# Prologue of the encoder block: staging of the first scale weights of the adaLN modulation, their DMA semaphores, and the order of the first PE work

A Trainium2 kernel in raw Bass, reviewed for correctness before it was run.

## The reference

~~~python
import jax, jax.numpy as jnp
from jax import lax
import numpy as np
D_MODEL = 2048
BATCH = 1
SEQ = 512
DEPTH = 1
GRID_W = 64
ROPE_THETA = 10000.0
Q_BLOCK = 128
RMS_EPS = 1e-6
MLA_HEADS = 8
MLA_Q_RANK = 512
MLA_KV_RANK = 256
MLA_NOPE_DIM = 128
MLA_ROPE_DIM = 64
MLA_V_DIM = 128
GQA_HEADS = 8
GQA_KV_HEADS = 2
GQA_HEAD_DIM = 128
GQA_GROUP = GQA_HEADS // GQA_KV_HEADS
N_EXPERTS = 16
EC_CAPACITY = 2
EXPERT_FF = 1024
IN_WIDTHS = (
    MLA_Q_RANK,
    MLA_KV_RANK,
    MLA_ROPE_DIM,
    GQA_HEADS * GQA_HEAD_DIM,
    GQA_KV_HEADS * GQA_HEAD_DIM,
    GQA_KV_HEADS * GQA_HEAD_DIM,
    D_MODEL,
    D_MODEL,
)
IN_COLS = sum(IN_WIDTHS)
IN_SPLITS = tuple(int(s) for s in np.cumsum(IN_WIDTHS)[:-1])
kernel_name = "hybrid_mla_gqa_axial_ec_moe_encoder"
def _rmsnorm(x, g):
    xf = x.astype(jnp.float32)
    y = xf * lax.rsqrt(jnp.mean(xf * xf, axis=-1, keepdims=True) + RMS_EPS)
    return (y * g.astype(jnp.float32)).astype(x.dtype)
def _rope_angles(pos, dim):
    half = dim // 2
    freqs = ROPE_THETA ** (-jnp.arange(half, dtype=jnp.float32) / half)
    return pos.astype(jnp.float32)[:, None] * freqs[None, :]
def _rope(x, ang):
    cos = jnp.cos(ang).astype(x.dtype)
    sin = jnp.sin(ang).astype(x.dtype)
    x1, x2 = jnp.split(x, 2, axis=-1)
    return jnp.concatenate([x1 * cos - x2 * sin, x1 * sin + x2 * cos], axis=-1)
def _axial_rope(x, ang_row, ang_col):
    xr, xc = jnp.split(x, 2, axis=-1)
    return jnp.concatenate([_rope(xr, ang_row), _rope(xc, ang_col)], axis=-1)
def _query_blocks(q):
    *lead, s, d = q.shape
    qb = q.reshape(*lead, s // Q_BLOCK, Q_BLOCK, d)
    return jnp.moveaxis(qb, -3, 0)
def _merge_blocks(ob):
    ob = jnp.moveaxis(ob, 0, -3)
    return ob.reshape(*ob.shape[:-3], -1, ob.shape[-1])
def _mla_attention(qn, qr, kn, kr, v):
    scale = (MLA_NOPE_DIM + MLA_ROPE_DIM) ** -0.5
    def block(args):
        qn_b, qr_b = args
        s = (jnp.einsum('bhqd,bhkd->bhqk', qn_b, kn, preferred_element_type=jnp.float32)
             + jnp.einsum('bhqr,bkr->bhqk', qr_b, kr, preferred_element_type=jnp.float32)) * scale
        p = jax.nn.softmax(s, axis=-1).astype(v.dtype)
        return jnp.einsum('bhqk,bhkd->bhqd', p, v)
    return _merge_blocks(lax.map(block, (_query_blocks(qn), _query_blocks(qr))))
def _gqa_attention(q, k, v):
    scale = GQA_HEAD_DIM ** -0.5
    def block(q_b):
        s = jnp.einsum('bngqd,bnkd->bngqk', q_b, k, preferred_element_type=jnp.float32) * scale
        p = jax.nn.softmax(s, axis=-1).astype(v.dtype)
        return jnp.einsum('bngqk,bnkd->bngqd', p, v)
    return _merge_blocks(lax.map(block, _query_blocks(q)))
def _expert_choice_ffn(h, w_router, w_e_gate, w_e_up, w_e_down):
    b, s, d = h.shape
    cap = EC_CAPACITY * s // N_EXPERTS
    logits = jnp.einsum('bsd,de->bse', h, w_router, preferred_element_type=jnp.float32)
    aff = jax.nn.softmax(logits, axis=-1)
    vals, idx = lax.top_k(jnp.swapaxes(aff, 1, 2), cap)
    xg = jax.vmap(lambda hb, ib: hb[ib])(h, idx)
    a = jnp.einsum('becd,edf->becf', xg, w_e_gate)
    u = jnp.einsum('becd,edf->becf', xg, w_e_up)
    y = jnp.einsum('becf,efd->becd', jax.nn.silu(a) * u, w_e_down)
    y = y * vals.astype(y.dtype)[..., None]
    return jax.vmap(lambda ib, yb: jnp.zeros((s, d), yb.dtype).at[ib.reshape(-1)].add(yb.reshape(-1, d)))(idx, y)
def _layer(x, c, w_ada, b_ada, g_mix, w_in, g_cq, g_ckv, w_uq, w_ukv, g_qn, g_kn,
           w_br_a, w_br_b, w_out, g_ffn, w_router, w_e_gate, w_e_up, w_e_down,
           ang_1d, ang_row, ang_col):
    b, s, d = x.shape
    mod = jnp.einsum('bd,de->be', jax.nn.silu(c), w_ada) + b_ada
    sh1, sc1, gt1, sh2, sc2, gt2 = jnp.split(mod[:, None, :], 6, axis=-1)
    h = _rmsnorm(x, g_mix) * (1 + sc1) + sh1
    z = h @ w_in
    cq, ckv, kr, qg, kg, vg, gate_a, gate_b = jnp.split(z, IN_SPLITS, axis=-1)
    q = (_rmsnorm(cq, g_cq) @ w_uq).reshape(b, s, MLA_HEADS, MLA_NOPE_DIM + MLA_ROPE_DIM)
    q = q.transpose(0, 2, 1, 3)
    qn, qr = q[..., :MLA_NOPE_DIM], _rope(q[..., MLA_NOPE_DIM:], ang_1d)
    kv = (_rmsnorm(ckv, g_ckv) @ w_ukv).reshape(b, s, MLA_HEADS, MLA_NOPE_DIM + MLA_V_DIM)
    kv = kv.transpose(0, 2, 1, 3)
    kn, va = kv[..., :MLA_NOPE_DIM], kv[..., MLA_NOPE_DIM:]
    kr = _rope(kr, ang_1d)
    o_a = _mla_attention(qn, qr, kn, kr, va)
    o_a = o_a.transpose(0, 2, 1, 3).reshape(b, s, MLA_HEADS * MLA_V_DIM)
    qb = _rmsnorm(qg.reshape(b, s, GQA_HEADS, GQA_HEAD_DIM), g_qn).transpose(0, 2, 1, 3)
    kb = _rmsnorm(kg.reshape(b, s, GQA_KV_HEADS, GQA_HEAD_DIM), g_kn).transpose(0, 2, 1, 3)
    vb = vg.reshape(b, s, GQA_KV_HEADS, GQA_HEAD_DIM).transpose(0, 2, 1, 3)
    qb = _axial_rope(qb, ang_row, ang_col).reshape(b, GQA_KV_HEADS, GQA_GROUP, s, GQA_HEAD_DIM)
    kb = _axial_rope(kb, ang_row, ang_col)
    o_b = _gqa_attention(qb, kb, vb).reshape(b, GQA_HEADS, s, GQA_HEAD_DIM)
    o_b = o_b.transpose(0, 2, 1, 3).reshape(b, s, GQA_HEADS * GQA_HEAD_DIM)
    merged = jax.nn.sigmoid(gate_a) * (o_a @ w_br_a) + jax.nn.sigmoid(gate_b) * (o_b @ w_br_b)
    x = x + gt1 * (merged @ w_out)
    h2 = _rmsnorm(x, g_ffn) * (1 + sc2) + sh2
    x = x + gt2 * _expert_choice_ffn(h2, w_router, w_e_gate, w_e_up, w_e_down)
    return x
def setup_inputs(seed: int = 0) -> dict:
    key = jax.random.key(seed)
    ks = jax.random.split(key, 24)
    f32 = jnp.float32
    L = DEPTH
    def w(k, shape, fan_in):
        return jax.random.normal(k, shape, f32) * (fan_in ** -0.5)
    def gain(k, shape):
        return 1.0 + 0.02 * jax.random.normal(k, shape, f32)
    return {
        "x": jax.random.normal(ks[0], (BATCH, SEQ, D_MODEL), f32),
        "c": jax.random.normal(ks[1], (BATCH, D_MODEL), f32),
        "w_ada": w(ks[2], (L, D_MODEL, 6 * D_MODEL), D_MODEL),
        "b_ada": 0.02 * jax.random.normal(ks[3], (L, 6 * D_MODEL), f32),
        "g_mix": gain(ks[4], (L, D_MODEL)),
        "w_in": w(ks[5], (L, D_MODEL, IN_COLS), D_MODEL),
        "g_cq": gain(ks[6], (L, MLA_Q_RANK)),
        "g_ckv": gain(ks[7], (L, MLA_KV_RANK)),
        "w_uq": w(ks[8], (L, MLA_Q_RANK, MLA_HEADS * (MLA_NOPE_DIM + MLA_ROPE_DIM)), MLA_Q_RANK),
        "w_ukv": w(ks[9], (L, MLA_KV_RANK, MLA_HEADS * (MLA_NOPE_DIM + MLA_V_DIM)), MLA_KV_RANK),
        "g_qn": gain(ks[10], (L, GQA_HEAD_DIM)),
        "g_kn": gain(ks[11], (L, GQA_HEAD_DIM)),
        "w_br_a": w(ks[12], (L, MLA_HEADS * MLA_V_DIM, D_MODEL), MLA_HEADS * MLA_V_DIM),
        "w_br_b": w(ks[13], (L, GQA_HEADS * GQA_HEAD_DIM, D_MODEL), GQA_HEADS * GQA_HEAD_DIM),
        "w_out": w(ks[14], (L, D_MODEL, D_MODEL), D_MODEL),
        "g_ffn": gain(ks[15], (L, D_MODEL)),
        "w_router": w(ks[16], (L, D_MODEL, N_EXPERTS), D_MODEL),
        "w_e_gate": w(ks[17], (L, N_EXPERTS, D_MODEL, EXPERT_FF), D_MODEL),
        "w_e_up": w(ks[18], (L, N_EXPERTS, D_MODEL, EXPERT_FF), D_MODEL),
        "w_e_down": w(ks[19], (L, N_EXPERTS, EXPERT_FF, D_MODEL), EXPERT_FF),
        "g_final": gain(ks[20], (D_MODEL,)),
    }
def reference(x, c, w_ada, b_ada, g_mix, w_in, g_cq, g_ckv, w_uq, w_ukv, g_qn, g_kn,
              w_br_a, w_br_b, w_out, g_ffn, w_router, w_e_gate, w_e_up, w_e_down, g_final):
    s = x.shape[1]
    rows = s // GRID_W
    t = jnp.arange(s)
    row = jnp.repeat(jnp.arange(rows), GRID_W)
    col = jnp.tile(jnp.arange(GRID_W), rows)
    ang_1d = _rope_angles(t, MLA_ROPE_DIM)
    ang_row = _rope_angles(row, GQA_HEAD_DIM // 2)
    ang_col = _rope_angles(col, GQA_HEAD_DIM // 2)
    for l in range(DEPTH):
        x = _layer(x, c, w_ada[l], b_ada[l], g_mix[l], w_in[l], g_cq[l], g_ckv[l], w_uq[l],
                   w_ukv[l], g_qn[l], g_kn[l], w_br_a[l], w_br_b[l], w_out[l], g_ffn[l],
                   w_router[l], w_e_gate[l], w_e_up[l], w_e_down[l], ang_1d, ang_row, ang_col)
    return _rmsnorm(x, g_final)
_drawn_inputs = setup_inputs
def setup_inputs(seed=0):
    import zlib
    import numpy as np
    out = dict(_drawn_inputs(seed))
    spreads = {}
    factors = {'g_mix': 6.085,
     'g_cq': 8.0,
     'g_ckv': 8.0,
     'g_qn': 8.0,
     'g_kn': 7.905,
     'g_ffn': 2.917,
     'g_final': 2.875}
    for name, (base, spread) in spreads.items():
        noise = np.random.default_rng([zlib.crc32(name.encode()), seed]).standard_normal(out[name].shape)
        drawn = base * np.exp(spread * noise) if base else spread * noise
        out[name] = __import__('jax').numpy.asarray(drawn.astype(out[name].dtype))
    for name, factor in factors.items():
        out[name] = (out[name] * factor).astype(out[name].dtype)
    return out
~~~

## The kernel before

This version passed the check below.

Parts that the change does not touch are left out, as marked.

~~~python
import math
from contextlib import ExitStack
import numpy as np
import concourse.bass as bass
from concourse import mybir
P = 128
D = 2048
S = 512
T = S // P
KD = D // P
QR, KVR, ROPE, DH = 512, 256, 64, 128
HM, HG, KVG = 8, 8, 2
LAT = QR + KVR + ROPE
GQ = (HG + 2 * KVG) * DH
NE, FF = 16, 1024
CAP = 2 * S // NE
W = 512
EPS = 1e-6
MLA_SCALE = float(DH + ROPE) ** -0.5
GQA_SCALE = float(DH) ** -0.5
NSTAGE, NSPLIT = 8, 2
ADA_W, NADA = 1024, 4
ADA_BLOCKS = 6 * D // ADA_W
ADA_FIRST = 4
AHEAD = 5
ADA_AT = [(0, 1), (2, 3, 4), (5, 6, 7), (8, 9), (10, 11), (12, 13), (14, 15), ()]
KVW = KVR + ROPE
HALF = (QR + KVW) // 2
NCOR = 3
SC_USES = 32 // NADA + 2
N_Z, N_GATE = 0, 40
N_BR = N_GATE + 64
N_OUT = N_BR + 32
N_EXP = N_OUT + 32
G_Z, G_GATE = 0, 20
G_BR = G_GATE + 32
G_OUT = G_BR + 32
G_EXP = G_OUT + 16
PAIRS = NE // 2
ROWS = 2
KG = KD // ROWS
DJ = ROWS // 2
EC, NSLOT = 6 * KG, 24 // ROWS
USES = EC // NSLOT
C_ID, C_FOLD, C_IOTA, C_QTAB = 0, 128, 192, 256
C_KC, C_KS, C_GC, C_GS, C_TRI, C_END = 768, 896, 1024, 1280, 1536, 1664
def shape_constants():
    half = ROPE // 2
    freqs = (np.float32(10000.0) ** (-np.arange(half, dtype=np.float32) / np.float32(half))).astype(np.float32)
    def tables(pos):
        a = pos.astype(np.float32)[:, None] * freqs[None, :]
        return np.cos(a).astype(np.float32), np.sin(a).astype(np.float32)
    t = np.arange(S)
    c1, s1 = tables(t)
    cr, sr = tables(t // 64)
    cc, sc = tables(t % 64)
    k = np.zeros((P, C_END), np.float32)
    k[:, C_ID:C_ID + P] = np.eye(P)
    k[:, C_FOLD:C_FOLD + 64] = np.concatenate([np.eye(64), np.eye(64)])
    k[:, C_IOTA:C_IOTA + 64] = np.arange(1, 65)[None, :]
    k[:, C_TRI:C_END] = np.triu(np.ones((P, P)))
    k[:, C_QTAB:C_QTAB + S] = np.concatenate([c1.T, c1.T, -s1.T, s1.T])
    def by_tile(a):
        return a.reshape(T, P, -1).transpose(1, 0, 2).reshape(P, -1)
    k[:, C_KC:C_KS] = by_tile(c1)
    k[:, C_KS:C_GC] = by_tile(s1)
    k[:, C_GC:C_GS] = by_tile(np.concatenate([cr, cc], 1))
    k[:, C_GS:C_TRI] = by_tile(np.concatenate([sr, sc], 1))
    return k
def encoder_block(nc, x, c, w_ada, b_ada, g_mix, w_in, g_cq, g_ckv, w_uq, w_ukv, g_qn, g_kn,
                  w_br_a, w_br_b, w_out, g_ffn, w_router, w_e_gate, w_e_up, w_e_down, g_final,
                  consts, sig_gates, out):
    F32, F32R = mybir.dt.float32, mybir.dt.float32r
    ALU, ACT, AX = mybir.AluOpType, mybir.ActivationFunctionType, mybir.AxisListType
    ds = bass.ds
    x_v = x[0].rearrange("(t p) d -> p t d", p=P)
    out_v = out[0].rearrange("(t p) d -> p t d", p=P)
    w_ada_v = w_ada[0].rearrange("(k p) n -> p k n", p=P)
    w_in_v = w_in[0].rearrange("(k p) n -> p k n", p=P)
    w_uq_v = w_uq[0].rearrange("(k p) n -> p k n", p=P)
# ... lines 81 to 91 left out
    with ctx:
        KB = 1024
        sizes = {"ring": 48 * KB, "ada": 20 * KB, "A": 64 * KB, "B": 37 * KB, "C": 32 * KB, "small": 6 * KB + 512}
        arena_at = (nc.sbuf_base + 31) // 32 * 32
        ctx.enter_context(nc.sbuf_tensor("arena", [P, sum(sizes.values()) // 4], F32))
# ... lines 97 to 102 left out
        def at(region, offset, name, shape, dt=F32):
            size = 4 * math.prod(shape[1:])
            assert offset + size <= sizes[region], (name, offset, size)
            return nc.alloc_sbuf_tensor_at(name, shape, dt, offset=base[region] + offset)
        stage = at("ring", 0, "stage", [P, NSTAGE, 2, W])
        w_hi = at("ring", 32 * KB, "w_hi", [P, NSPLIT, 2, W], F32R)
        w_lo = at("ring", 40 * KB, "w_lo", [P, NSPLIT, 2, W], F32R)
        ada_tile = at("ada", 0, "ada_tile", [P, NADA, ADA_W])
        ada_acc = at("ada", 16 * KB, "ada_acc", [P, ADA_W])
        sil32 = at("ada", 16 * KB, "sil32", [P, KD, 32])
        zeros = at("ada", 18 * KB, "zeros", [P, W])
        sh_tile = at("B", 13 * KB, "sh_tile", [P, 4, ADA_W])
        sh_tiles = [sh_tile[:, i, :] for i in range(4)] + [ada_tile[:, i, :] for i in range(NADA)]
        sh_acc = [at("B", (29 + 4 * i) * KB, f"sh_acc{i}", [P, ADA_W]) for i in range(2)]
        sc_rows = at("B", 0, "sc_rows", [P, W])
        wq = at("ada", 0, "wq", [P, 2, 4, 256])
        wkv = at("ada", 8 * KB, "wkv", [P, 2, 2, 256])
        q_stage = at("ada", 0, "q_stage", [P, T, DH])
        k_stage = at("ada", 2 * KB, "k_stage", [P, T, DH])
        cqT = at("ada", 12 * KB, "cqT", [P, 4, S])
        gt_row = at("ada", 0, "gt_row", [P, D])
        sel = at("ada", 8 * KB, "sel", [P, T, 2, CAP])
        selT = at("ada", 10 * KB, "selT", [P, S], F32R)
        h2T = at("ada", 12 * KB, "h2T", [P, 2, S])
        w_rt = at("ada", 16 * KB, "w_rt", [P, KD, NE])
        tri = at("ada", 10 * KB, "tri", [P, P])
        over = at("ada", 10 * KB + 512, "over", [P, T, 2, NE])
        limits = at("ada", 11 * KB, "limits", [NE, 2, P])
        w_rta = at("ada", 18 * KB, "w_rta", [P, KD, NE])
        shiftT = at("ada", 17 * KB, "shiftT", [NE, P])
        shift_row = at("ada", 17 * KB + 512, "shift_row", [P, NE])
        hT_hi = at("A", 0, "hT_hi", [P, KD, S], F32R)
        hT_lo = at("A", 32 * KB, "hT_lo", [P, KD, S], F32R)
        oT_hi = at("A", 0, "oT_hi", [P, KD, S], F32R)
        oT_lo = at("A", 32 * KB, "oT_lo", [P, KD, S], F32R)
        mT_hi = at("A", 0, "mT_hi", [P, KD, S], F32R)
        mT_lo = at("A", 32 * KB, "mT_lo", [P, KD, S], F32R)
        xgT = at("A", 0, "xgT", [P, KD, 2, CAP])
        heT = at("A", 8 * KB, "heT", [P, 8, P])
        sg = at("A", 12 * KB, "sg", [P, 2, W])
        y32 = [at("A", (16 + 2 * i) * KB, f"y32_{i}", [P, W]) for i in range(4)]
        y_lo = [at("A", (16 + 2 * i) * KB, f"y_lo_{i}", [P, W], F32R) for i in range(4)]
        y_hi = [at("A", (24 + 2 * i) * KB, f"y_hi_{i}", [P, W], F32R) for i in range(2)]
        diag1 = [at("A", (16 + 2 * i) * KB, f"diag1_{i}", [P, 4, P]) for i in range(4)]
        affT = at("A", 0, "affT", [64, S // 2])
        work = at("A", KB, "work", [64, 2, S // 2])
        top = at("A", 3 * KB, "top", [64, CAP])
        top_rev = at("A", 3 * KB + 256, "top_rev", [32, CAP])
        top_all = at("A", 3 * KB + 512, "top_all", [32, CAP])
# ... lines 152 to 158 left out
        res = [at("A", 8 * i * KB, f"res{i}", [P, D]) for i in (0, 1, 6, 7)]
        x_sb = at("B", 0, "x_sb", [P, T, D])
        zc = at("B", 0, "zc", [P, T, LAT])
        zg = at("B", 13 * KB, "zg", [P, T, GQ])
# ... lines 163 to 177 left out
        NR = (HG + KVG) * 2 * 32
# ... lines 179 to 199 left out
        def small(name, shape, dt=F32):
            o = small_at[0]
            small_at[0] += (4 * math.prod(shape[1:]) + 31) // 32 * 32
            return at("small", o, name, shape, dt)
        ident = small("ident", [P, P])
        iota = small("iota", [P, 64])
# ... lines 206 to 230 left out
        bank = [ctx.enter_context(nc.psum_tensor(f"bank{i}", [P, W], F32)) for i in range(8)]
        def sem(name):
            return ctx.enter_context(nc.semaphore(name))
        stage_full = [sem(f"stage_full{i}") for i in range(NSTAGE)]
        hi_ready, lo_ready, chunk_used = sem("hi_ready"), sem("lo_ready"), sem("chunk_used")
        acc_done, acc_free = sem("acc_done"), sem("acc_free")
        consts_in, ident_in, rows_in = sem("consts_in"), sem("ident_in"), sem("rows_in")
        x_in = [sem(f"x_in{t}") for t in range(T)]
        cols_done, cols_ready, sigc_ready, siluc_ready = sem("cols_done"), sem("cols_ready"), sem("sigc_ready"), sem("siluc_ready")
        ada_full = [sem(f"ada_full{i}") for i in range(NADA)]
        ada_done, ada_col_done, ada_col_ready = sem("ada_done"), sem("ada_col_done"), sem("ada_col_ready")
        act_seq, dve_seq, pool_seq = sem("act_seq"), sem("dve_seq"), sem("pool_seq")
        a1_ready = sem("a1_ready")
        std_ready, rstd_ready, xn_ready = sem("std_ready"), sem("rstd_ready"), sem("xn_ready")
        xT_done, xT_act, xT_dve = sem("xT_done"), sem("xT_act"), sem("xT_dve")
        h32_ready, hT_hi_ready, hT_lo_ready = sem("h32_ready"), sem("hT_hi_ready"), sem("hT_lo_ready")
        sh_full = [sem(f"sh_full{i}") for i in range(4)]
        sc_used, sc_rows_ready, sc_col_done, sh_done = sem("sc_used"), sem("sc_rows_ready"), sem("sc_col_done"), sem("sh_done")
        cor_full = [sem(f"cor_full{i}") for i in range(NCOR)]
# ... lines 250 to 266 left out
            sem("sq2_seq"), sem("shift_done"), sem("shift_ready"), sem("wrta_ready"), sem("h2T_act"))
        choice_ready, choice_done = sem("choice_ready"), sem("choice_done")
        wr_in, std2_ready, rstd2_ready, xn2_ready = sem("wr_in"), sem("std2_ready"), sem("rstd2_ready"), sem("xn2_ready")
        h2T_done, h2T_ready, logit_done = sem("h2T_done"), sem("h2T_ready"), sem("logit_done")
        lsub_ready, lexp_ready, aff_ready, affT_done = sem("lsub_ready"), sem("lexp_ready"), sem("aff_ready"), sem("affT_done")
        e_full = [sem(f"e_full{i}") for i in range(NSLOT)]
        e_used = sem("e_used")
        sel_ready, selT_done, selT_ready, val_done, val_ready = sem("sel_ready"), sem("selT_done"), sem("selT_ready"), sem("val_done"), sem("val_ready")
        gather_done, xg_ready, sgm_ready, silu_ready, he_ready = (
            sem("gather_done"), sem("xg_ready"), sem("sgm_ready"), sem("silu_ready"), sem("he_ready"))
        tr_done, heT_ready = sem("tr_done"), sem("heT_ready")
        y32_ready, yhi_ready, ylo_ready = sem("y32_ready"), sem("yhi_ready"), sem("ylo_ready")
        scat_done, scat_added = sem("scat_done"), sem("scat_added")
        gf_in, std3_ready, rstd3_ready, res_ready = sem("gf_in"), sem("std3_ready"), sem("rstd3_ready"), sem("res_ready")
        stored = sem("stored")
        def shift_slot(m):
            if m < KD:
                return m % 4, sh_full[m % 4], 16 * (m // 4) + 16
            turn, i = (m - KD) // 8, (m - KD) % 8
            if i < 4:
                return i, sh_full[i], 16 * (KD // 4 + turn) + 16
            return i, ada_full[i - 4], 16 * (SC_USES - 2 + turn) + 16
        block = ctx.enter_context(nc.Block())
        def wait_bank(eng, blk, b, n_end):
            if b < 3:
                eng.wait_ge(acc_done, 3 * blk + b + 1)
            else:
                eng.wait_ge(chunk_used, n_end + NSPLIT)
        @block.sync
        def _(sp):
            def load_chunk(n, c, src):
                sp.wait_ge(lo_ready, n + 1)
                width = src.shape[2]
                sp.dma_start(stage[:, c % NSTAGE, :, 0:width], src).then_inc(stage_full[c % NSTAGE], 16)
            def load_ada(m, k, r):
                sp.wait_ge(ada_done, m + 1)
                sp.dma_start(ada_tile[:, k % NADA, :], w_ada_v[:, k, ds(r * ADA_W, ADA_W)]).then_inc(ada_full[k % NADA], 16)
            for row, n, src in ((32, 16, c[0]), (0, 16, g_mix[0]), (16, 16, g_ffn[0]), (48, 4, g_cq[0]), (52, 2, g_ckv[0])):
                sp.dma_start(prow[row:row + n, :], src.rearrange("(k p) -> k p", p=P)).then_inc(rows_in, 16)
            sp.dma_start(brow[:, :], b_ada[0].rearrange("(k p) -> k p", p=P)).then_inc(rows_in, 16)
            sp.dma_start(ffn_rows[0:KG, :, :], g_ffn[0].rearrange("(k p j) -> k p j", p=P, j=ROWS)).then_inc(rows_in, 16)
            sp.dma_start(ffn_rows[KG:3 * KG, :, :], b_ada[0, 3 * D:5 * D].rearrange("(k p j) -> k p j", p=P, j=ROWS)).then_inc(rows_in, 16)
            sp.dma_start(ident[:, :], consts[:, C_ID:C_FOLD]).then_inc(ident_in, 16)
            for t in range(T):
                sp.dma_start(x_sb[:, t, :], x_v[:, t, :]).then_inc(x_in[t], 16)
            for dst, a, b in ((iota, C_IOTA, C_QTAB), (qtab, C_QTAB, C_KC)):
                sp.dma_start(dst[:, :], consts[:, a:b]).then_inc(consts_in, 16)
            sc_count, sh_count = [0], [0]
            def load_scale(n):
                for _ in range(n):
                    m = sc_count[0]
                    sc_count[0] += 1
                    if m >= NADA:
                        sp.wait_ge(sc_used, m - NADA + 1)
                    k, col = 2 * (m % 8), D + W * (m // 8)
                    sp.dma_start(ada_tile[:, m % NADA, :].rearrange("p (k n) -> p k n", k=2), w_ada_v[:, k:k + 2, col:col + W])\
                        .then_inc(ada_full[m % NADA], 16)
            def load_shift(n):
                for _ in range(n):
                    m = sh_count[0]
                    sh_count[0] += 1
                    if m == 0:
                        sp.wait_ge(xT_done, 16)
                    if m >= KD + 8:
                        sp.wait_ge(sh_done, m - 7)
                    elif m >= KD + 4:
                        sp.wait_ge(sc_used, 32)
                    elif m >= 4:
                        sp.wait_ge(sh_done, m - 3)
                    i, full, _ = shift_slot(m)
                    sp.dma_start(sh_tiles[i], w_ada_v[:, m % KD, ADA_W * (m // KD):ADA_W * (m // KD + 1)]).then_inc(full, 16)
            def load_latent(n):
                c8, col, width = n // 2, QR * (n % 2), (QR, KVW)[n % 2]
                load_chunk(N_Z + n, n, w_in_v[:, 2 * c8:2 * c8 + 2, col:col + width])
            def load_gqa(n):
                j, c8 = (n - 16) // 8, n % 8
                load_chunk(N_Z + n, n, w_in_v[:, 2 * c8:2 * c8 + 2, LAT + W * j:LAT + W * (j + 1)])
            load_scale(6)
            load_latent(0)
            load_latent(1)
            load_scale(2)
            for q in range(1, 4):
                load_scale(2)
                load_latent(4 * q - 2)
                load_shift(1)
                load_scale(2)
                load_latent(4 * q - 1)
                load_shift(1)
                load_scale(4)
                load_latent(4 * q)
                load_shift(1)
                load_latent(4 * q + 1)
                load_shift(2)
            load_latent(14)
            load_shift(2)
            load_latent(15)
# ... lines 363 to 408 left out
            def head_weights(b, H):
# ... lines 410 to 412 left out
                sp.dma_start(wkv[:, b, :, :], w_ukv_v[:, :, ds(H * 256, 256)]).then_inc(hw_full[b], 16)
            sp.wait_ge(ada_done, NADA + KD * (ADA_BLOCKS - ADA_FIRST))
            head_weights(0, 0)
            head_weights(1, 1)
# ... lines 417 to 438 left out
            sp.dma_start(w_rt[:, :, :].rearrange("p (k j) n -> p k j n", j=ROWS), w_router_v).then_inc(wr_in, 16)
            sp.dma_start(tri[:, :], consts[:, C_TRI:C_END]).then_inc(wr_in, 16)
            for t in range(T):
                sp.wait_ge(m_lo, min(KD, 4 * t + 7))
# ... lines 443 to 446 left out
            def load_expert_chunk(p, c, last_pair):
# ... lines 448 to 456 left out
                else:
                    src = (w_gate_v, w_up_v, w_down_v)[stage_of][g][:, ds(2 * p + e, 1), :]
                    dst = slot[:, :, :].rearrange("p j n -> p (j n)").unsqueeze(1)
                sp.dma_start(dst, src).then_inc(e_full[c % NSLOT], 16)
            for cc in range(NSLOT):
                if cc < 4:
# ... lines 463 to 485 left out
            sp.wait_ge(stored, 16 * 2 * T)
        @block.tensor
        def _(pe):
            mm = nc.tensor.matmul
            pe.sem_inc(chunk_used, NSPLIT)
            pe.wait_ge(rows_in, 16 * 8)
            pe.wait_ge(ident_in, 16)
            nc.tensor.transpose(bank[5][:, 0:54], prow[:, :], ident[0:54, 0:54])
            nc.tensor.transpose(bank[5][:, 64:160], brow[:, :], ident[0:96, 0:96])
            for j in range(ROWS):
                last = nc.tensor.transpose(bank[5][:, 160 + 3 * KG * j:160 + 3 * KG * (j + 1)], ffn_rows[:, :, j], ident[0:3 * KG, 0:3 * KG])
            last.then_inc(cols_done, 1)
            def ada_columns(i, done, count, ada_acc=ada_acc, by_rows=False):
                ada_rows = ada_acc[:, :].rearrange("q (k p j) -> q k p j", p=P, j=ROWS)
                pe.wait_ge(done, count)
                pe.wait_ge(ada_col_ready, i + 1)
                for i in range(8):
# ... lines 503 to 507 left out
            def later_columns(r, by_rows=False):
                ada_columns(r - 2, ada_done, KD * (r - ADA_FIRST + 1) + NADA, by_rows=by_rows)
            def dense_block(n0, g0, chunks, k0, act_hi, act_lo, weights_stationary, ready=None, ready_from=0, before=None, free_from=None):
                for cc in range(chunks):
# ... lines 512 to 517 left out
                    for b in range(4):
# ... lines 519 to 521 left out
                        for i, (a, w) in enumerate(passes):
                            if b == 0 and i == 2:
                                pe.wait_ge(lo_ready, n0 + cc + 1 + NSTAGE)
                            for kk in range(2):
                                first = cc == 0 and i == 0 and kk == 0
                                end = cc == chunks - 1 and i == 2 and kk == 1
                                k = 2 * cc + kk + k0
                                if weights_stationary:
                                    last = mm(bank[b][:, :], w[:, s, kk, b * P:(b + 1) * P], a[:, k, :], start=first, stop=end)
                                else:
                                    last = mm(bank[b][:, :], a[:, k, b * P:(b + 1) * P], w[:, s, kk, :], start=first, stop=end)
                        if b == 3:
                            last.then_inc(chunk_used, 1)
                        elif cc == chunks - 1:
                            last.then_inc(acc_done, 1)
            for t in range(T):
                pe.wait_ge(xn_ready, t + 1)
                for i in range(4):
                    if t:
                        pe.wait_ge((xT_act, xT_dve)[i // 2], 2 * (t - 1) + i % 2 + 1)
                    for kk in range(4):
                        k = 4 * i + kk
                        last = nc.tensor.transpose(bank[i][:, kk * P:(kk + 1) * P], x_sb[:, t, k * P:(k + 1) * P], ident[:, :])
                    last.then_inc(xT_done, 1)
            pe.wait_ge(consts_in, 16 * 2)
            def scale_unit(q, u):
                m = 8 * q + 2 * u
                if u == 0:
                    pe.wait_ge(siluc_ready, 2)
                for j in range(4):
                    if j % 2 == 0:
                        pe.wait_ge(ada_full[(m + j // 2) % NADA], 16 * ((m + j // 2) // NADA) + 16)
                    tile = ada_tile[:, (m + j // 2) % NADA, j % 2 * W:(j % 2 + 1) * W]
                    last = mm(bank[7][32 * j:32 * j + 32, :], sil32[:, 4 * u + j, :], tile, start=u == 0, stop=u == 3)
                last.then_inc(sc_used, 2)
            def scale_columns(q):
                pe.wait_ge(sc_rows_ready, q + 1)
                for i in range(4):
                    last = mm(bank[7][:, i:i + 1], sc_rows[:, i * P:(i + 1) * P], ones[:, 0:1], start=True, stop=True)
                last.then_inc(sc_col_done, 1)
            def latent_chunk(n, between):
                cc, second = n // 2, n % 2
                pe.wait_ge(hT_lo_ready, 2 * cc + 2)
                pe.wait_ge(hi_ready, N_Z + n + 1)
                s = n % NSPLIT
                for b in range(4):
                    if b == 2:
                        between()
                    if not second:
                        parts = [(bank[b][:, :], 0, W)]
                    elif b < 3:
                        parts = [(bank[4 + b][:, 0:KVW], 0, KVW)]
                    else:
                        parts = [(bank[4][:, KVW:W], 0, W - KVW), (bank[5][:, KVW:2 * KVW + KVW - W], W - KVW, KVW)]
                    for i, (a, w) in enumerate([(hT_hi, w_hi), (hT_lo, w_hi), (hT_hi, w_lo)]):
                        if b == 0 and i == 2:
                            pe.wait_ge(lo_ready, N_Z + n + 1 + NSTAGE)
                        for kk in range(2):
                            first = cc == 0 and i == 0 and kk == 0 and not (second and b != 2)
                            end = cc == 7 and i == 2 and kk == 1 and not (second and b < 2)
                            for acc, w0, w1 in parts:
                                last = mm(acc, a[:, 2 * cc + kk, b * P:(b + 1) * P], w[:, s, kk, w0:w1], start=first, stop=end)
                    if b == 3:
                        last.then_inc(chunk_used, 1)
                    elif cc == 7:
                        last.then_inc(acc_done, 1)
            for b in (4, 5):
                mm(bank[b][:, :], ident[:, :], zeros[:, :], start=True, stop=False)
            for u in range(4):
                scale_unit(0, u)
            scale_columns(0)
            for n in range(16):
                q, u = n // 4, n % 4
                if q < 3 and u == 3:
                    scale_columns(q + 1)
                if n == 14:
                    shift_columns(0)
                def between():
                    if q < 3:
                        for v in ((0,), (1,), (2, 3), ())[u]:
                            scale_unit(q + 1, v)
                latent_chunk(n, between)
            def shift_ahead(cc):
                if cc == 3:
                    shift_columns(1)
            def correction(cc):
                half, u = cc // 4, cc % 4
                if cc == 0:
                    pe.wait_ge(sh32_ready, 2)
# ... lines 611 to 634 left out
            for i in range(7):
                if i >= 4:
                    pe.wait_ge(pro_ready, i - 3)
                for t in range(T):
                    src = kr2[:, t, :] if i == 6 else zc[:, t, i * P:(i + 1) * P]
                    last = nc.tensor.transpose(bank[4 + i % 4][:, t * P:(t + 1) * P], src, ident[:, :])
                last.then_inc(pro_done, 1)
            def project_mla(H, b, use):
# ... lines 643 to 704 left out
            with pe.Fori(0, 2) as n:
                for g in range(4):
                    H = 4 * n + g + HM
# ... lines 708 to 774 left out
            pe.wait_ge(shift_ready, 1)
            mm(bank[7][:, 64:64 + NE], shiftT[:, :], ident[0:NE, 0:NE], start=True, stop=True).then_inc(shift_done, 1)
            for j in (2, 3):
                dense_block(N_OUT + 8 * j, G_OUT + 4 * j, 8, 0, mT_hi, mT_lo, False, before=route_beside(j - 1))
# ... lines 779 to 796 left out
            for i in range(2):
                pe.wait_ge(choice_ready, i + 2)
                nc.tensor.transpose(bank[5 + 2 * i][:, 0:NE], limits[:, i, :], ident[0:NE, 0:NE]).then_inc(choice_done, 1)
            pe.wait_ge(choice_ready, 5)
            mm(bank[4][:, 0:P], tri[:, :], over[:, :, :, :], start=True, stop=False)
# ... lines 802 to 865 left out
            def pe_pair(p, first, last_pair):
# ... lines 867 to 880 left out
                for g in range(KG):
# ... lines 882 to 884 left out
                    if ROWS * (g + 1) == 4:
# ... lines 886 to 889 left out
                        for t in range(T):
                            last = nc.tensor.transpose(bank[4][:, t * P:(t + 1) * P], sel[:, t, :, :], ident[:, :])
                        last.then_inc(selT_done, 1)
                        for t in range(T):
# ... lines 894 to 900 left out
                for h in range(2):
# ... lines 902 to 904 left out
                    for f in range(4):
                        last = nc.tensor.transpose(bank[6 + h][:, f * P:(f + 1) * P], he_rows[:, f // dj, :, f % dj], ident[:, :])
                    last.then_inc(tr_done, 1)
                if not last_pair:
# ... lines 909 to 936 left out
                mm(bank[4 + t][:, :], selT[:, t * P:(t + 1) * P].bitcast(F32), y32[3][:, :], start=True, stop=True).then_inc(scat_done, 1)
        @block.scalar
        def _(act):
            A = nc.scalar.activation
            def hi(n, c, width=W):
                act.wait_ge(stage_full[c % NSTAGE], 2 * (n - c % NSTAGE) + 16)
                act.wait_ge(chunk_used, n + 1)
                A(w_hi[:, c % NSPLIT, :, 0:width], stage[:, c % NSTAGE, :, 0:width], ACT.Copy).then_inc(hi_ready, 1)
            def load_table(function):
                A(unused[:, :], ones[:, 0:1], function)
            act.sem_inc(acc_free, 4)
            act.sem_inc(exp_done, 4)
            act.sem_inc(v_ready, 1)
            act.wait_ge(cols_ready, 2)
            A(siluc[:, :], pcol[:, 32:48], ACT.Sigmoid).then_inc(sigc_ready, 1)
            def transposed_x(t):
                for i in range(2):
                    act.wait_ge(xT_done, 4 * t + i + 1)
                    A(xT[:, 4 * i:4 * i + 4, t * P:(t + 1) * P], bank[i][:, :].rearrange("p (k q) -> p k q", k=4), ACT.Copy).then_inc(xT_act, 1)
            for t in range(T):
                act.wait_ge(x_in[t], 16)
                if t:
                    act.wait_ge(act_seq, t)
                A(junk[:, :], x_sb[:, t, :], ACT.Square, accum_out=ssq[:, t:t + 1]).then_inc(act_seq, 1)
                act.wait_ge(act_seq, t + 1)
                A(rstd[:, t:t + 1], ssq[:, t:t + 1], ACT.Sqrt, bias=eps_c[:, :], scale=1.0 / D).then_inc(std_ready, 1)
                if t:
                    transposed_x(t - 1)
            transposed_x(T - 1)
            def scaled_hi(q):
                act.wait_ge(a1_ready, q + 1)
                if q == 0:
                    act.wait_ge(xT_act, 8)
                    act.wait_ge(xT_dve, 8)
                for k in range(4 * q, 4 * q + 4):
                    A(hT_hi[:, k, :], xT[:, k, :], ACT.Copy, scale=a1[:, k:k + 1]).then_inc(hT_hi_ready, 1)
# ... lines 973 to 1002 left out
            shifted_hi(3)
            def latent_squares(col, size, stat, first):
                for t in range(T):
                    act.wait_ge(act_seq, first + t)
                    A(zjunk[:, 0:size], zc[:, t, col:col + size], ACT.Square, accum_out=zssq[:, stat, t:t + 1]).then_inc(act_seq, 1)
            def head_squares(j, b):
                act.wait_ge(acc_free, G_Z + 8 + 4 * j + b + 5)
# ... lines 1010 to 1032 left out
            def gate_block(j, first):
                for cc in range(2, 8):
# ... lines 1035 to 1037 left out
                    if first and cc == 6:
                        act.wait_ge(act_seq, 4 + 8 + 48)
                        A(zr[:, 0:12, :], zssq[:, 0:12, :], ACT.Sqrt, bias=eps_c[:, :], scale=1.0 / DH)
                        A(zr[:, 12, :], zssq[:, 12, :], ACT.Sqrt, bias=eps_c[:, :], scale=1.0 / QR)
                        A(zr[:, 13, :], zssq[:, 13, :], ACT.Sqrt, bias=eps_c[:, :], scale=1.0 / KVR).then_inc(zstd_ready, 1)
                for b in range(4):
                    wait_bank(act, G_GATE // 4 + j, b, N_GATE + 8 + 8 * j)
# ... lines 1045 to 1083 left out
            with act.Fori(0, 3) as i:
                for b in (1, 0):
                    H = 2 * i + 2 - b
# ... lines 1087 to 1095 left out
            with act.Fori(0, 2) as n:
                for g in range(4):
                    H = 4 * n + g + HM
# ... lines 1099 to 1146 left out
            act.wait_ge(std2_ready, 1)
            A(rstd[:, 8:12], ssq[:, 4:8], ACT.Sqrt, bias=eps_c[:, :], scale=1.0 / D).then_inc(std2_ready, 1)
            def normalised(t):
                A(xn[:, t, :].rearrange("q (k j p) -> q k j p", j=ROWS, p=P), x1[:, t, :].rearrange("q (k p j) -> q k j p", p=P, j=ROWS),
# ... lines 1151 to 1187 left out
            def final_std(t):
                act.wait_ge(std3_ready, t + 1)
                A(ssq[:, 12 + t:13 + t], ssq[:, 8 + t:9 + t], ACT.Sqrt, bias=eps_c[:, :], scale=1.0 / D).then_inc(rstd3_ready, 1)
            def act_pair(p, first, last_pair):
                if first:
# ... lines 1193 to 1229 left out
        def _(dve):
            V = nc.vector
# ... lines 1232 to 1255 left out
            dve.wait_ge(cols_done, 1)
            V.tensor_copy(pcol[:, :], bank[5][:, 0:54]).then_inc(cols_ready, 1)
            V.tensor_copy(bcol[:, :], bank[5][:, 64:160]).then_inc(cols_ready, 1)
            dve.wait_ge(cols_ready, 2)
            ffn_cols = bank[5][:, 160:160 + 3 * KD].rearrange("p (j s k) -> p s k j", j=ROWS, s=3)
            V.tensor_copy(pcol[:, 16:32].rearrange("p (k j) -> p k j", j=ROWS), ffn_cols[:, 0, :, :]).then_inc(cols_ready, 1)
            V.tensor_copy(bcol[:, 48:80].rearrange("p (s k j) -> p s k j", s=2, j=ROWS), ffn_cols[:, 1:3, :, :]).then_inc(cols_ready, 1)
            dve.wait_ge(cols_ready, 4)
            dve.wait_ge(sigc_ready, 1)
            V.tensor_tensor(siluc[:, :], siluc[:, :], pcol[:, 32:48], ALU.mult).then_inc(siluc_ready, 1)
            dve.wait_ge(siluc_ready, 1)
            V.tensor_copy(sil32[:, :, 0:1], siluc[:, :].unsqueeze(2)).then_inc(siluc_ready, 1)
            def transposed_x(t):
                for i in range(2, 4):
                    dve.wait_ge(xT_done, 4 * t + i + 1)
                    V.tensor_copy(xT[:, 4 * i:4 * i + 4, t * P:(t + 1) * P], bank[i][:, :].rearrange("p (k q) -> p k q", k=4)).then_inc(xT_dve, 1)
            for t in range(T):
                dve.wait_ge(std_ready, t + 1)
                V.reciprocal(rstd[:, 4 + t:5 + t], rstd[:, t:t + 1]).then_inc(rstd_ready, 1)
                dve.wait_ge(rstd_ready, t + 1)
                V.tensor_scalar(x_sb[:, t, :], x_sb[:, t, :], rstd[:, 4 + t:5 + t], None, ALU.mult).then_inc(xn_ready, 1)
                if t:
                    transposed_x(t - 1)
            transposed_x(T - 1)
            def shift_steps(n):
                for _ in range(n):
# ... lines 1282 to 1284 left out
                    i, full, count = shift_slot(m)
                    dve.wait_ge(full, count)
                    if k == 0:
                        V.tensor_scalar(sh_acc[half][:, :], sh_tiles[i], siluc[:, 0:1], None, ALU.mult).then_inc(sh_done, 1)
# ... lines 1289 to 1293 left out
            def ada_step(k, r):
                m = KD * (r - ADA_FIRST) + k
                dve.wait_ge(ada_full[k % NADA], 16 * (SC_USES + 4 * (r - ADA_FIRST) + k // NADA + 1))
                if k == 0:
                    dve.wait_ge(ada_col_done, r - 1)
                    V.tensor_scalar(ada_acc[:, :], ada_tile[:, 0, :], siluc[:, 0:1], None, ALU.mult).then_inc(ada_done, 1)
                else:
                    dve.wait_ge(ada_done, m + NADA)
                    V.scalar_tensor_tensor(ada_acc[:, :], ada_tile[:, k % NADA, :], siluc[:, k:k + 1], ada_acc[:, :],
                                           ALU.mult, ALU.add).then_inc(ada_done, 1)
# ... lines 1304 to 1414 left out
            def qr_rotate(H):
                dve.wait_ge(qr_done, H + 1)
                V.tensor_tensor(qr[:, :], bank[5][:, :], qtab[:, :], ALU.mult).then_inc(qr_ready, 1)
            def negative_max(H, b, scale):
                for qb in range(4):
# ... lines 1420 to 1440 left out
            with dve.Fori(0, 3) as i:
                for b in (1, 0):
                    H = 2 * i + 2 - b
# ... lines 1444 to 1451 left out
            with dve.Fori(0, 2) as n:
                for g in range(4):
                    H = 4 * n + g + HM
# ... lines 1455 to 1458 left out
            output_lo(HM + HG - 1)
            def gate_diag(col, dst):
                V.tensor_tensor(dst[:, :, :], ident[:, :].unsqueeze(1).broadcast_to([P, 4, P]),
                                modcol[:, ds(col, 4)].unsqueeze(2).broadcast_to([P, 4, P]), ALU.mult).then_inc(diag_ready, 1)
            def gate_row(q, j):
                dve.wait_ge(row_done, q + 1)
# ... lines 1465 to 1680 left out
        def _(pool):
            G = nc.gpsimd
# ... lines 1683 to 1691 left out
            for dst, src in loads[:2]:
                pool.dma_start(dst, src.rearrange("p (t f) -> p t f", t=T)).then_inc(tab_in, 16)
            for dst, src in loads[2:]:
                pool.dma_start(dst, src.rearrange("p (t h f) -> p t h f", t=T, h=2)).then_inc(tab_in, 16)
            for h in range(HG + KVG):
                g = g_qn if h < HG else g_kn
# ... lines 1698 to 1713 left out
            NH = HG + KVG
# ... lines 1715 to 1733 left out
            for h in range(HG + 1):
                H = HM + h
# ... lines 1736 to 1753 left out
_INS = ["x", "c", "w_ada", "b_ada", "g_mix", "w_in", "g_cq", "g_ckv", "w_uq", "w_ukv", "g_qn", "g_kn",
        "w_br_a", "w_br_b", "w_out", "g_ffn", "w_router", "w_e_gate", "w_e_up", "w_e_down", "g_final"]
def kernel(**inputs):
# ... lines 1757 to 1762 left out
    for name in _INS:
        a = _np.ascontiguousarray(inputs[name])
        arrays[f"in_{name}"] = a
        args.append(nc.dram_tensor(f"in_{name}", a.shape, _mybir.dt.from_np(a.dtype), kind="ExternalInput").ap())
    k = shape_constants()
    arrays["in_consts"] = k
    args.append(nc.dram_tensor("in_consts", k.shape, _mybir.dt.float32, kind="ExternalInput").ap())
    args.append(nc.dram_tensor("sig_gates", (2 * D, S), _mybir.dt.float32, kind="Internal").ap())
    args.append(nc.dram_tensor("out_0", (1, S, D), _mybir.dt.float32, kind="ExternalOutput").ap())
# ... lines 1772 to 1775 left out
~~~

## The change

The change loads all eight weight tiles of the first scale quarter at once into the part of region A that `hT_hi` occupies later, so the first `scale_unit` calls no longer wait for `ada_tile` slots to free up. The PE work is reordered: the zero-fill of banks 4 and 5 and the first scale unit now sit between the x transposes. The `iota` and `qtab` loads move behind the first weights, and the Sqrt table is loaded ahead of its first use. `scale_slot`, `shift_slot` and `SC_USES` carry the new semaphore counts.

~~~diff
--- before.py
+++ after.py
@@ -26,9 +26,9 @@
 ADA_AT = [(0, 1), (2, 3, 4), (5, 6, 7), (8, 9), (10, 11), (12, 13), (14, 15), ()]
 KVW = KVR + ROPE
 HALF = (QR + KVW) // 2
 NCOR = 3
-SC_USES = 32 // NADA + 2
+SC_USES = 32 // NADA + 1
 N_Z, N_GATE = 0, 40
 N_BR = N_GATE + 64
 N_OUT = N_BR + 32
 N_EXP = N_OUT + 32
@@ -132,8 +132,9 @@
         shiftT = at("ada", 17 * KB, "shiftT", [NE, P])
         shift_row = at("ada", 17 * KB + 512, "shift_row", [P, NE])
         hT_hi = at("A", 0, "hT_hi", [P, KD, S], F32R)
         hT_lo = at("A", 32 * KB, "hT_lo", [P, KD, S], F32R)
+        first_scale = at("A", 0, "first_scale", [P, 8, ADA_W])
         oT_hi = at("A", 0, "oT_hi", [P, KD, S], F32R)
         oT_lo = at("A", 32 * KB, "oT_lo", [P, KD, S], F32R)
         mT_hi = at("A", 0, "mT_hi", [P, KD, S], F32R)
         mT_lo = at("A", 32 * KB, "mT_lo", [P, KD, S], F32R)
@@ -278,14 +279,20 @@
         y32_ready, yhi_ready, ylo_ready = sem("y32_ready"), sem("yhi_ready"), sem("ylo_ready")
         scat_done, scat_added = sem("scat_done"), sem("scat_added")
         gf_in, std3_ready, rstd3_ready, res_ready = sem("gf_in"), sem("std3_ready"), sem("rstd3_ready"), sem("res_ready")
         stored = sem("stored")
+        def scale_slot(m):
+            if m < 4:
+                return first_scale[:, m, :], ada_full[m], 16
+            if m < 8:
+                return first_scale[:, m, :], sh_full[m - 4], 16
+            return ada_tile[:, m % NADA, :], ada_full[m % NADA], 16 * (m // NADA)
         def shift_slot(m):
             if m < KD:
-                return m % 4, sh_full[m % 4], 16 * (m // 4) + 16
+                return m % 4, sh_full[m % 4], 16 * (m // 4) + 32
             turn, i = (m - KD) // 8, (m - KD) % 8
             if i < 4:
-                return i, sh_full[i], 16 * (KD // 4 + turn) + 16
+                return i, sh_full[i], 16 * (KD // 4 + turn) + 32
             return i, ada_full[i - 4], 16 * (SC_USES - 2 + turn) + 16
         block = ctx.enter_context(nc.Block())
         def wait_bank(eng, blk, b, n_end):
             if b < 3:
@@ -308,20 +315,18 @@
             sp.dma_start(ffn_rows[KG:3 * KG, :, :], b_ada[0, 3 * D:5 * D].rearrange("(k p j) -> k p j", p=P, j=ROWS)).then_inc(rows_in, 16)
             sp.dma_start(ident[:, :], consts[:, C_ID:C_FOLD]).then_inc(ident_in, 16)
             for t in range(T):
                 sp.dma_start(x_sb[:, t, :], x_v[:, t, :]).then_inc(x_in[t], 16)
-            for dst, a, b in ((iota, C_IOTA, C_QTAB), (qtab, C_QTAB, C_KC)):
-                sp.dma_start(dst[:, :], consts[:, a:b]).then_inc(consts_in, 16)
             sc_count, sh_count = [0], [0]
             def load_scale(n):
                 for _ in range(n):
                     m = sc_count[0]
                     sc_count[0] += 1
-                    if m >= NADA:
+                    if m >= 8 + NADA:
                         sp.wait_ge(sc_used, m - NADA + 1)
                     k, col = 2 * (m % 8), D + W * (m // 8)
-                    sp.dma_start(ada_tile[:, m % NADA, :].rearrange("p (k n) -> p k n", k=2), w_ada_v[:, k:k + 2, col:col + W])\
-                        .then_inc(ada_full[m % NADA], 16)
+                    tile, full, _ = scale_slot(m)
+                    sp.dma_start(tile.rearrange("p (k n) -> p k n", k=2), w_ada_v[:, k:k + 2, col:col + W]).then_inc(full, 16)
             def load_shift(n):
                 for _ in range(n):
                     m = sh_count[0]
                     sh_count[0] += 1
@@ -340,12 +345,13 @@
                 load_chunk(N_Z + n, n, w_in_v[:, 2 * c8:2 * c8 + 2, col:col + width])
             def load_gqa(n):
                 j, c8 = (n - 16) // 8, n % 8
                 load_chunk(N_Z + n, n, w_in_v[:, 2 * c8:2 * c8 + 2, LAT + W * j:LAT + W * (j + 1)])
-            load_scale(6)
+            load_scale(8)
             load_latent(0)
             load_latent(1)
-            load_scale(2)
+            for dst, a, b in ((iota, C_IOTA, C_QTAB), (qtab, C_QTAB, C_KC)):
+                sp.dma_start(dst[:, :], consts[:, a:b]).then_inc(consts_in, 16)
             for q in range(1, 4):
                 load_scale(2)
                 load_latent(4 * q - 2)
                 load_shift(1)
@@ -533,27 +539,17 @@
                         if b == 3:
                             last.then_inc(chunk_used, 1)
                         elif cc == chunks - 1:
                             last.then_inc(acc_done, 1)
-            for t in range(T):
-                pe.wait_ge(xn_ready, t + 1)
-                for i in range(4):
-                    if t:
-                        pe.wait_ge((xT_act, xT_dve)[i // 2], 2 * (t - 1) + i % 2 + 1)
-                    for kk in range(4):
-                        k = 4 * i + kk
-                        last = nc.tensor.transpose(bank[i][:, kk * P:(kk + 1) * P], x_sb[:, t, k * P:(k + 1) * P], ident[:, :])
-                    last.then_inc(xT_done, 1)
-            pe.wait_ge(consts_in, 16 * 2)
             def scale_unit(q, u):
                 m = 8 * q + 2 * u
                 if u == 0:
                     pe.wait_ge(siluc_ready, 2)
                 for j in range(4):
+                    tile, full, count = scale_slot(m + j // 2)
                     if j % 2 == 0:
-                        pe.wait_ge(ada_full[(m + j // 2) % NADA], 16 * ((m + j // 2) // NADA) + 16)
-                    tile = ada_tile[:, (m + j // 2) % NADA, j % 2 * W:(j % 2 + 1) * W]
-                    last = mm(bank[7][32 * j:32 * j + 32, :], sil32[:, 4 * u + j, :], tile, start=u == 0, stop=u == 3)
+                        pe.wait_ge(full, count)
+                    last = mm(bank[7][32 * j:32 * j + 32, :], sil32[:, 4 * u + j, :], tile[:, j % 2 * W:(j % 2 + 1) * W], start=u == 0, stop=u == 3)
                 last.then_inc(sc_used, 2)
             def scale_columns(q):
                 pe.wait_ge(sc_rows_ready, q + 1)
                 for i in range(4):
@@ -584,15 +580,30 @@
                     if b == 3:
                         last.then_inc(chunk_used, 1)
                     elif cc == 7:
                         last.then_inc(acc_done, 1)
-            for b in (4, 5):
-                mm(bank[b][:, :], ident[:, :], zeros[:, :], start=True, stop=False)
-            for u in range(4):
+            for t in range(T):
+                pe.wait_ge(xn_ready, t + 1)
+                for i in range(4):
+                    if t:
+                        pe.wait_ge((xT_act, xT_dve)[i // 2], 2 * (t - 1) + i % 2 + 1)
+                    for kk in range(4):
+                        k = 4 * i + kk
+                        last = nc.tensor.transpose(bank[i][:, kk * P:(kk + 1) * P], x_sb[:, t, k * P:(k + 1) * P], ident[:, :])
+                    last.then_inc(xT_done, 1)
+                if t == 0:
+                    pe.wait_ge(cols_ready, 4)
+                    for b in (4, 5):
+                        mm(bank[b][:, :], ident[:, :], zeros[:, :], start=True, stop=False)
+                if t == 2:
+                    scale_unit(0, 0)
+            for u in range(1, 4):
                 scale_unit(0, u)
             scale_columns(0)
             for n in range(16):
                 q, u = n // 4, n % 4
+                if n == 8:
+                    pe.wait_ge(consts_in, 16 * 2)
                 if q < 3 and u == 3:
                     scale_columns(q + 1)
                 if n == 14:
                     shift_columns(0)
@@ -948,8 +959,9 @@
             act.sem_inc(exp_done, 4)
             act.sem_inc(v_ready, 1)
             act.wait_ge(cols_ready, 2)
             A(siluc[:, :], pcol[:, 32:48], ACT.Sigmoid).then_inc(sigc_ready, 1)
+            load_table(ACT.Sqrt)
             def transposed_x(t):
                 for i in range(2):
                     act.wait_ge(xT_done, 4 * t + i + 1)
                     A(xT[:, 4 * i:4 * i + 4, t * P:(t + 1) * P], bank[i][:, :].rearrange("p (k q) -> p k q", k=4), ACT.Copy).then_inc(xT_act, 1)
~~~

## The check

The check is the build for the chip, then a run in the instruction-level simulator with its race detector on. The run must end, and the outputs must be finite and agree with the reference within bounds. The ways it can end:

A. it passes
B. a data race: two accesses to the same memory (SBUF, PSUM or DRAM) that nothing orders, a PSUM bank conflict among them
C. a semaphore race: a wait that different increments can meet, or an increment or clear that is not ordered with a wait and can change what the wait sees
D. deadlock or hang: instructions wait on each other for ever, whether the build finds the cycle, the simulator stops, or the run times out
E. NaN or inf turns up in an output or on the way
F. wrong values: finite, but they differ from the reference by more than the check allows
G. a read of memory that was never written or still holds another tile's data, or an access out of bounds
H. the build refuses the kernel: no space, an operand or instruction that the hardware rules do not allow, or a check of the builder such as low-precision accumulation
I. the chip stops the program with an error

## The review, before the run

**Buffer first_scale.** It is 8 × 4 KB = 32 KB at A+0, exactly the bytes of `hT_hi`. PE reads it in `scale_unit(0, 0..3)`. ACT overwrites it in `scaled_hi(0)` behind `act.wait_ge(a1_ready, q + 1)`, which follows `scale_columns(0)` on PE, so that reuse is ordered. The placement of `junk`, written by ACT during the squares, is not shown. If it lay in A's first 32 KB, it would collide with these loads.

**Totals.** `ada_full[i]` gets 1 use from m<4 and 6 from m=8..31, so 7, then 2 shift turns.
- `SC_USES` = 9 fits that. The first shift use waits 16·(9−2)+16 = 128, which is the eighth use. `ada_step` first waits 16·10 = 160, the tenth.
- `sh_full[i]` gets one extra use. Shift m=0 waits 32, and m=16 waits 16·4+32 = 96, the sixth use.
- m=8 waits 16·2 = 32, the second use.

All totals are right.

**Order of increments against waits.** This is the least trusted place. Before the change, a load of tile m≥4 waited for `sc_used`, so PE had passed its wait on `ada_full[m % NADA]` before the next DMA on that semaphore was issued. The guard is now `if m >= 8 + NADA:`, so m=8..11 go out with no wait on `sc_used`.

Their data slots in `ada_tile` are indeed free, but their semaphores are not. m=0 and m=8 both increment `ada_full[0]` by 16, and likewise for slots 1 to 3.

SP has little between them. `load_latent(0)` and `load_latent(1)` wait only for `lo_ready` 1 and 2. The convention `lo_ready >= n + 1 + NSTAGE` for finished chunks implies that an initial credit covers those values. The constant loads wait for nothing. So PE's wait for 16 in `scale_unit(0, 0)` can see increments from m=0, from m=8, or a mix.

The Trainium skill, "DMA: Bandwidth & Descriptors", says completions are not FIFO per issuing engine. It also says two DMAs in flight on one semaphore can meet a wait before the first has landed.

`sh_full` has the same gap. `first_scale` m=4 signals `sh_full[0]`, and so does shift tile 0, whose load waits only `sp.wait_ge(xT_done, 16)`. PE reaches `xT_done` 16 after t=3, but waits for `sh_full[0] >= 16` later, in `scale_unit(0, 2)`. Nothing puts the second increment behind that wait.

The old code kept such cases apart everywhere: `x_in` per t, `ident_in` apart from `consts_in`, and shift tiles on `ada_full` behind `sc_used` 32. The simulated values would probably be right, since m=0 is issued far ahead of m=8. The risk is therefore the race detector rather than the numbers.

**PSUM.** The zero matmuls into banks 4 and 5 come behind `pe.wait_ge(cols_ready, 4)`, so DVE's four copies out of bank 5 are finished. Scale units accumulate in bank 7 and the interleaved transposes use banks 0..3, so there is no overlap. Unit 0 alone has `start=True`, with no other bank 7 group between.

**zeros, sil32, ones.** `zeros` was ordered through the xn chain before, and `xn_ready` 1 still stands in front. `sil32` is behind `siluc_ready` 2. `load_table(ACT.Sqrt)` reads `ones` after `cols_ready` 2. `eps_c` has the same early ordering on ACT, so a setup in the same DVE prologue is plausible but not visible.

**Deadlock.** m=12 waits `sc_used` 9, which comes from unit (1,0) inside latent chunk 0, and everything that needs is already loaded. `consts_in` at n=8 depends on two unconditional DMAs. No cycle found.

**Numerics.** The same products and accumulation order per bank; nothing new.

Chances: A 22%, B 9%, C 62%, D 2%, E 1%, F 2%, G 1%, H 1%, I 0%.

Forecast: C

## The result

The version failed with a semaphore race.

~~~text
SemaphoreRace: PE (I-1586) waits for semaphore $124 ada_full0 >= 16, which can be met by SP (I-207) (incremented it to 16) and also by SP (I-221) (incremented it to 32): on hardware the wait may pass after either.
~~~

## The repair

A later version passed the same check. Against the failing version:

~~~diff
--- before.py
+++ after.py
@@ -21,19 +21,19 @@
 NSTAGE, NSPLIT = 8, 2
 ADA_W, NADA = 1024, 4
 ADA_BLOCKS = 6 * D // ADA_W
 ADA_FIRST = 4
 AHEAD = 5
 ADA_AT = [(0, 1), (2, 3, 4), (5, 6, 7), (8, 9), (10, 11), (12, 13), (14, 15), ()]
 KVW = KVR + ROPE
 HALF = (QR + KVW) // 2
 NCOR = 3
-SC_USES = 32 // NADA + 1
+SC_USES = 24 // NADA + 2
 N_Z, N_GATE = 0, 40
 N_BR = N_GATE + 64
 N_OUT = N_BR + 32
 N_EXP = N_OUT + 32
 G_Z, G_GATE = 0, 20
 G_BR = G_GATE + 32
 G_OUT = G_BR + 32
 G_EXP = G_OUT + 16
 PAIRS = NE // 2
@@ -275,29 +275,27 @@
         sel_ready, selT_done, selT_ready, val_done, val_ready = sem("sel_ready"), sem("selT_done"), sem("selT_ready"), sem("val_done"), sem("val_ready")
         gather_done, xg_ready, sgm_ready, silu_ready, he_ready = (
             sem("gather_done"), sem("xg_ready"), sem("sgm_ready"), sem("silu_ready"), sem("he_ready"))
         tr_done, heT_ready = sem("tr_done"), sem("heT_ready")
         y32_ready, yhi_ready, ylo_ready = sem("y32_ready"), sem("yhi_ready"), sem("ylo_ready")
         scat_done, scat_added = sem("scat_done"), sem("scat_added")
         gf_in, std3_ready, rstd3_ready, res_ready = sem("gf_in"), sem("std3_ready"), sem("rstd3_ready"), sem("res_ready")
         stored = sem("stored")
         def scale_slot(m):
-            if m < 4:
-                return first_scale[:, m, :], ada_full[m], 16
             if m < 8:
-                return first_scale[:, m, :], sh_full[m - 4], 16
-            return ada_tile[:, m % NADA, :], ada_full[m % NADA], 16 * (m // NADA)
+                return first_scale[:, m, :], sh_full[m // 2], 32
+            return ada_tile[:, m % NADA, :], ada_full[m % NADA], 16 * ((m - 8) // NADA) + 16
         def shift_slot(m):
             if m < KD:
-                return m % 4, sh_full[m % 4], 16 * (m // 4) + 32
+                return m % 4, sh_full[m % 4], 16 * (m // 4) + 48
             turn, i = (m - KD) // 8, (m - KD) % 8
             if i < 4:
-                return i, sh_full[i], 16 * (KD // 4 + turn) + 32
+                return i, sh_full[i], 16 * (KD // 4 + turn) + 48
             return i, ada_full[i - 4], 16 * (SC_USES - 2 + turn) + 16
         block = ctx.enter_context(nc.Block())
         def wait_bank(eng, blk, b, n_end):
             if b < 3:
                 eng.wait_ge(acc_done, 3 * blk + b + 1)
             else:
                 eng.wait_ge(chunk_used, n_end + NSPLIT)
         @block.sync
         def _(sp):
@@ -326,18 +324,19 @@
                     k, col = 2 * (m % 8), D + W * (m // 8)
                     tile, full, _ = scale_slot(m)
                     sp.dma_start(tile.rearrange("p (k n) -> p k n", k=2), w_ada_v[:, k:k + 2, col:col + W]).then_inc(full, 16)
             def load_shift(n):
                 for _ in range(n):
                     m = sh_count[0]
                     sh_count[0] += 1
                     if m == 0:
                         sp.wait_ge(xT_done, 16)
+                        sp.wait_ge(sc_used, 8)
                     if m >= KD + 8:
                         sp.wait_ge(sh_done, m - 7)
                     elif m >= KD + 4:
                         sp.wait_ge(sc_used, 32)
                     elif m >= 4:
                         sp.wait_ge(sh_done, m - 3)
                     i, full, _ = shift_slot(m)
                     sp.dma_start(sh_tiles[i], w_ada_v[:, m % KD, ADA_W * (m // KD):ADA_W * (m // KD + 1)]).then_inc(full, 16)
             def load_latent(n):
~~~

## Which parts matter

Each of these was run through the same check:

- only the part of the repair at lines 30 to 30 (from `SC_USES = 32 // NADA + 1`) of the failing version: failed with a semaphore race, as before
- only the part of the repair at lines 284 to 294 (from `if m < 4:`) of the failing version: failed with a semaphore race ("SemaphoreRace: SP (I-231) increments semaphore 145:sh_full1 from 32 to 48 and is not ordered after PE (I-1613)'s wait for it >= 32, which can be met by SP (I-209) (incremented it to 16), SP (I-210) (incremented it to 32) and also by SP (I-210) (incremented it to 32) and this update: on hardware the wait may pass after either.")
- only the part of the repair at lines 335 to 335 (from `if m >= KD + 8:`) of the failing version: failed with a semaphore race, as before
- the repair without its part at lines 30 to 30 (from `SC_USES = 32 // NADA + 1`) of the failing version: deadlocked ("DeadlockException: Deadlock detected! / simulate(): machine quiescent with 41 timeline(s) still parked — deadlock: /   core 0 I-10598: parked on SemWait { wait: SyncWait { sync_type: semaphore, id: 162, ant_name: Some("zr_ready"), wait_mode: sem_ge_imm, wait_value: Some(1), wait_reg: None }, receive_overhead_ns: 8 }")
- the repair without its part at lines 284 to 294 (from `if m < 4:`) of the failing version: failed with a semaphore race, as before
- the repair without its part at lines 335 to 335 (from `if m >= KD + 8:`) of the failing version: failed with a semaphore race ("SemaphoreRace: SP (I-231) increments semaphore 145:sh_full1 from 32 to 48 and is not ordered after PE (I-1613)'s wait for it >= 32, which can be met by SP (I-209) (incremented it to 16), SP (I-210) (incremented it to 32) and also by SP (I-210) (incremented it to 32) and this update: on hardware the wait may pass after either.")

## Why

**The fault.** In the failing version two loads share each semaphore `ada_full[0..3]`, and nothing holds the second behind PE's wait for the first. `scale_slot` gives tiles m<4 `ada_full[m]`, and tiles m≥8 `ada_full[m % NADA]`. Tiles 0 and 8 therefore both add 16 to `ada_full[0]`.

The old guard `if m >= NADA:` kept every second use of a slot behind `sc_used`. The new guard, `if m >= 8 + NADA:`, lets tiles 8 to 11 go out with no wait on `sc_used`. Tiles 10 and 11 do stand behind shift tile 0's wait for `xT_done` 16, but PE reaches that before unit (0,1) waits for tiles 2 and 3. Their data slots in `ada_tile` are free, but their semaphores are not.

**The message.** The wait `ada_full0 >= 16` can only be `scale_slot(0)` in `scale_unit(0, 0)`, since tile 8 waits for 32. Counting one number per wait and per DMA:
- `load_scale(8)` gives I-207 to I-214, with tile 0 at I-207.
- Two latent chunks of a wait and a DMA each give I-215 to I-218.
- The two constant loads are I-219 and I-220.
- I-221 is tile 8.

These are the two SP instructions in the message. SP reaches I-221 whether or not PE has passed its wait.

**What the repair does.** The part at 284 moves all eight first tiles onto `sh_full[m // 2]`, and PE waits for 32. The two tiles of one unit share a semaphore, and 32 is the total of both, so neither can stand in for the other. `ada_full[0]` then starts with tile 8. Its next user, tile 12, waits for `sc_used` 9, which PE reaches only after unit (1,0) has waited for tiles 8 and 9.

That part alone leaves a race on `sh_full1`. Counting on, I-231 is the load of shift tile 1, and I-209 and I-210 are scale tiles 2 and 3. Shift tiles 0 and 1 are held behind PE only by `xT_done` 16. That orders them after unit (0,0), which PE runs at t=2, but not after units (0,1) to (0,3), which follow the transposes. Shift tiles 2 and 3 also come after the wait for `sc_used` 12 in front of scale tile 15, so they are ordered.

The added `sp.wait_ge(sc_used, 8)` closes this: `sc_used` reaches 8 with the last matmul of unit (0,3), behind the waits of all four units. The repair without this line reports the same `sh_full1` race. The failing version has the same gap by reading, between scale tiles 4 and 5 and shift tiles 0 and 1 on `sh_full[0]` and `sh_full[1]`; its run reported only `ada_full0`.

**SC_USES.** This line has no part in the race. `ada_full[i]` now serves 6 scale tiles and 2 shift tiles, 8 uses before those of `ada_step`, so 24 // 4 + 2 = 8 is right. With 9, the first shift use would wait for 16·7 + 16 = 128, while only 7·16 = 112 has been added.

On DVE, the step of shift tile 20 waits for 128 before its `sh_done` increment. On SP, the wait for `sh_done` 21 stands before the load of tile 28, which would bring `ada_full[0]` to 128. Each would wait for the other. The run without this line did deadlock, but its message prints only a wait on `zr_ready`, whose producer is in lines left out, so this cycle is arithmetic and not shown.

**Verdict.** The repair cures the fault: each of these waits can now be met only by its own loads. No single part passes, and leaving any one out fails, so all three are needed together. The moved transposes, the early Sqrt table load, the late constant loads and the `first_scale` placement are unchanged in the version that passes.

## On a chip

It could do harm: the Trainium skill's page "DMA: Bandwidth & Descriptors" says a wait on a semaphore shared by two DMAs in flight can pass before the first has fully landed, because early engine completions of the second fill the count, and stale data was seen on trn2 in such a case. PE would then read part of `first_scale[:, 0, :]` too early and compute wrong scale columns with no error. Several large loads lie between tiles 0 and 8, so it may be rare; no run on a chip is shown.

## The review in hindsight

The review was right. The step that decided it was to separate the slot from its semaphore: "Their data slots in `ada_tile` are indeed free, but their semaphores are not." It then checked that nothing on SP between tile 0 and tile 8 waits for PE, and named the wait for 16 in `scale_unit(0, 0)`, which is the one in the message.

It also found the second gap: `sh_full[0]` shared by scale tile 4 and shift tile 0, behind `xT_done` 16 only, while PE waits on it later in `scale_unit(0, 2)`. The runs with part of the repair show that the order of the shift loads against PE's `sh_full` waits matters.

It found all totals correct and did not let that settle the matter. That holds: the failing version's counts add up, and the race is about which increment meets an intermediate value.

## What to carry to other kernels

When a change gives a load a new buffer but keeps an old semaphore, check the semaphore's reuse apart from the buffer's: before each increment, the waits on earlier values of that semaphore must be known to have passed, or the loads that those waits count must be known to have landed. Correct totals do not show this. Where two loads share one semaphore with no wait between them, check that the consumer waits for the sum of both and that the next increment is held behind that wait, or is issued only once both loads are known to have landed. When uses move from one semaphore to another, recompute every later count on both, since one left too high can deadlock.
